# A change to a kernel

A Trainium2 kernel in raw Bass. Each change is traced through the code before it is run; then its result is given, and at the end why.

## The inputs

From the reference program:

~~~python
D_MODEL = 1024
BATCH = 1
SEQ = 256
DEPTH = 2
N_MIXERS = 2
N_A_LAYERS = (DEPTH + 1) // 2
N_B_LAYERS = DEPTH // 2
Q_BLOCK = 128
SB_HEADS = 16
SB_HEAD_DIM = D_MODEL // SB_HEADS
DSA_HEADS = 16
DSA_LATENT = 128
DSA_V_DIM = D_MODEL // DSA_HEADS
IDX_HEADS = 8
IDX_DIM = 64
TOPK_MAX = 256
DSA_IN = DSA_HEADS * DSA_LATENT + DSA_LATENT + IDX_HEADS * IDX_DIM + IDX_DIM + IDX_HEADS
NUM_BUCKETS = 32
MAX_DISTANCE = 128
FFN_DIM = 2816
CONV_W = 3
RMS_EPS = 1e-6
NEG = -1e30
DEPTH_2 = 1
MIX_WIDTH = D_MODEL
ATTN_HEAD_DIM = 64
ATTN_WIDTH = MIX_WIDTH // 2
ATTN_HEADS = ATTN_WIDTH // ATTN_HEAD_DIM
ATTN_KV_HEADS = ATTN_HEADS // 4
ATTN_KV_WIDTH = ATTN_KV_HEADS * ATTN_HEAD_DIM
WINDOW = 128
ATTN_BLOCK = 128
HGRN_KEY_DIM = 128
HGRN_WIDTH = MIX_WIDTH - ATTN_WIDTH
HGRN_HEADS = HGRN_WIDTH // HGRN_KEY_DIM
HGRN_VAL_DIM = HGRN_WIDTH // HGRN_HEADS
HGRN_KEY_WIDTH = HGRN_HEADS * HGRN_KEY_DIM
CHUNK = 64
IN_COLS = sum(IN_SPLITS)
CONV_WIDTH = 3
N_MOD = 6
EPS = 1e-6
def setup_inputs(seed=0):
    out = dict(first_inputs(seed))
    for name, value in second_inputs(seed + 1).items():
        if name != "x":
            out[name + "_2"] = value
    return out
def setup_inputs(seed=0):
    import zlib
    import numpy as np
    out = dict(_drawn_inputs(seed))
    spreads = {}
    factors = {'ada_b': 3.166,
     'norm_mix': 2.838,
     'dsa_q_norm': 8.0,
     'dsa_k_norm': 8.0,
     'ffn_conv_b': 8.0,
     'mix_norm_g_2': 4.412,
     'b_in_2': 4.715,
     'attn_sinks_2': 64.0,
     'attn_out_g_2': 27.07,
     'hgrn_lb_logits_2': 8.0,
     'hgrn_out_g_2': 8.0,
     'ffn_norm_g_2': 3.934,
     'conv_b_2': 22.126}
    for name, (base, spread) in spreads.items():
        noise = np.random.default_rng([zlib.crc32(name.encode()), seed]).standard_normal(out[name].shape)
        drawn = base * np.exp(spread * noise) if base else spread * noise
        out[name] = __import__('jax').numpy.asarray(drawn.astype(out[name].dtype))
    for name, factor in factors.items():
        out[name] = (out[name] * factor).astype(out[name].dtype)
    return out
~~~

## The kernel

This version passes the check below. Parts that the changes do not touch are left out, as marked.

~~~python
from contextlib import ExitStack
import numpy as np
import concourse.bass as bass
from concourse import mybir
F32 = mybir.dt.float32
BF16 = mybir.dt.bfloat16
I32 = mybir.dt.int32
ACT = mybir.ActivationFunctionType
ALU = mybir.AluOpType
AXX = mybir.AxisListType.X
T = 256
D = 1024
P = 128
KC = D // P
SLAB = 256
NSLOT = 6
# ... lines 17 to 23 left out
OUT_SLOTS = ((3, 4, 5, 2), (3, 4, 5, 2), (2, 3, 4, 5))
# ... lines 25 to 48 left out
class Count:
    def __init__(self, by=1):
        self.by, self.n = by, 0
    def next(self, k=1):
        self.n += k
        return self.value()
    def value(self, ago=0):
        return self.by * (self.n - ago)
# ... lines 57 to 63 left out
def build(nc, A, out):
    es = ExitStack()
    with es:
        def sb(name, shape, dt=F32):
            return es.enter_context(nc.sbuf_tensor(name, shape, dt))
        sems = {}
        def sem(name, by=1):
            s = es.enter_context(nc.semaphore(name))
            sems[name] = (s, by)
            return s
# ... lines 74 to 76 left out
        hT = sb("hT", [P, KC, T])
# ... lines 78 to 85 left out
        NROW = 7
        ffn_work = sb("ffn_work", [P, 3, 2, T])
        prow = ffn_work.rearrange("p a b t -> p (a b t)")[:, 0:(NROW + 1) * P].rearrange("p (r n) -> p r n", r=NROW + 1)
        pcol = sb("pcol", [P, NROW * P])
        cond = sb("cond", [P, 2 * KC])
# ... lines 91 to 105 stand in the diff
        vtok = sb("vtok", [P, 2, T])
        att_work = sb("att_work", [P, 8, 384])
        shift_rows = att_work.rearrange("p h n -> p (h n)")[:, 0:3 * SLAB].rearrange("p (s n) -> p s n", s=3)
        esp, prob = att_work[:, 0:4, :], att_work[:, 4:8, :]
        wi_rows = sb("wi_rows", [P, T])
# ... lines 111 to 156 left out
        PS = es.enter_context(nc.psum_tensor("PS", [P, 8, 512], F32))
        unit_full = [sem(f"unit_full{u}") for u in range(4)]
        unit_read = [sem(f"unit_read{u}") for u in range(4)]
        slot_loaded = [sem(f"slot_loaded{s}", 16) for s in range(NSLOT)]
        slot_used = [sem(f"slot_used{s}") for s in range(NSLOT)]
# ... lines 162 to 185 left out
        h_ready = sem("h_ready")
        mod_ready = sem("mod_ready")
        dve_step = sem("dve_step")
        act_step = sem("act_step")
        conv_ready = sem("conv_ready")
# ... lines 191 to 197 stand in the diff
        rel_ready = sem("rel_ready")
        rel_stored = sem("rel_stored", 16)
        bias_loaded = sem("bias_loaded", 16)
        lat_ready = sem("lat_ready")
        kw_ready = sem("kw_ready")
# ... lines 203 to 290 left out
        def sb_slot(i, s):
            return s + (3 if i == 1 else 0)
# ... lines 293 to 295 left out
        def _(sp):
            bk = Book(sems)
            def slot_free(s):
                c = bk(f"slot_used{s}")
                if c.n:
                    sp.wait_ge(slot_used[s], c.value())
                c.next()
            def load(s, dst, src):
                sp.dma_start(dst, src).then_inc(slot_loaded[s], 16)
            def load_ada(l, n, ks=range(KC)):
                for k in ks:
                    c = bk(f"ada_used{k}")
                    if c.n:
                        sp.wait_ge(ada_used[k], c.value())
# ... lines 310 to 325 left out
            def load_ffn(l, first=0):
                if not first:
                    load_ffn_step(l, 0, 0)
                for n in range(10):
                    load_ffn_step(l, n + 1, 3 - 3 * (n % 2))
                    if l == 0 and n == 4:
                        sp.wait_ge(rel_ready, 1)
# ... lines 333 to 337 left out
            def load_rows(group, loaded):
                for t, row, n, rows_of in group:
                    sp.dma_start(prow[row:row + n, t, :], rows_of).then_inc(loaded, 16)
# ... lines 341 to 351 left out
            sp.dma_start(slot[0][:, 0:4, :], kslab(sb_w_in)[:, 0:4, 0:SLAB]).then_inc(first_half_loaded, 16)
# ... lines 353 to 357 left out
            sp.dma_start(rel_rows[:, :], A["rel_bias"][:, :]).then_inc(small_loaded, 16)
            sp.dma_start(uv_w[:, :, :], A["dsa_w_uv"][0].rearrange("h l v -> l h v")).then_inc(small_loaded, 16)
# ... lines 360 to 395 left out
            sp.wait_ge(rel_stored, 16)
            sp.wait_ge(mods_full, 6)
# ... lines 398 to 411 left out
            sp.wait_ge(mixed_ready, 1)
            g = A["final_norm_g_2"]
            sp.dma_start(final_g[:, :], bass.AP(tensor=g.tensor, offset=g.offset, ap=[[0, P], [1, D]])).then_inc(final_loaded, 16)
            load_ffn(2, 1)
            for n in range(4):
                tt, lo = n // 2, n % 2 * 512
                sp.wait_ge(o_ready, n + 1)
                sp.dma_start(out[0, tt * P:(tt + 1) * P, lo:lo + 512],
                             oT[:, 2 * n:2 * n + 2, :].rearrange("p c t -> p (c t)")).then_inc(out_stored, 16)
            sp.wait_ge(out_stored, 64)
        @block.gpsimd
        def _(pool):
            def step(ins):
                step.n += 1
                ins.then_inc(pool_step, 1)
                pool.wait_ge(pool_step, step.n)
            step.n = 0
            step(pool.memset(ident[:, :], 0.0))
            pool.affine_select(out=ident[:, :], in_=ident[:, :], compare_op=ALU.not_equal, fill=1.0,
# ... lines 431 to 437 stand in the diff
                                        base=-32 * n, pattern=[[-1, 32]], channel_multiplier=1))
            step(pool.memset(quarter[:, :], 0.0))
            for n in range(4):
# ... lines 441 to 449 stand in the diff
            step(pool.memset(causal, 0.0))
            for lo in (0, T):
                last = pool.affine_select(out=causal[:, lo:lo + P], in_=causal[:, lo:lo + P], compare_op=ALU.is_ge, fill=NEG,
                                          base=0, pattern=[[-1, P]], channel_multiplier=1)
            last.then_inc(causal_ready, 1)
            pool.wait_ge(rel_cols_ready, 1)
            step(pool.memset(rel_dist[:, :], NEG))
            for b, near, far in bucket_ranges():
                last = pool.tensor_copy(rel_dist[:, T - 1 - far:T - near],
                                        rel_cols[:, b:b + 1].to_broadcast([H, far - near + 1]))
            last.then_inc(rel_ready, 1)
            for x in range(5):
                n = 64 >> x
                step(pool.memset(same_b[:, x, :], 1.0))
                v = same_b[:, x, :].rearrange("p (b w) -> p b w", w=n)
                step(pool.affine_select(out=v, in_=v, compare_op=ALU.is_ge, fill=0.0, base=0,
                                        pattern=[[-n, P // n], [0, n]], channel_multiplier=1))
                step(pool.affine_select(out=v, in_=v, compare_op=ALU.is_ge, fill=0.0, base=n - 1,
                                        pattern=[[n, P // n], [0, n]], channel_multiplier=-1))
                step(pool.affine_select(out=same_b[:, x, :], in_=same_b[:, x, :], compare_op=ALU.is_ge, fill=0.0, base=0,
                                        pattern=[[1, P]], channel_multiplier=-1))
            step(pool.memset(band_b[:, :], 0.0))
            for lo, op, cm in ((0, ALU.is_ge, 1), (P, ALU.is_gt, -1), (T, ALU.is_ge, 1)):
                last = pool.affine_select(out=band_b[:, lo:lo + P], in_=band_b[:, lo:lo + P], compare_op=op, fill=NEG,
                                          base=0, pattern=[[-cm, P]], channel_multiplier=cm)
            last.then_inc(band_ready, 1)
        @block.tensor
        def _(pe):
            bk = Book(sems)
            mm = pe.matmul
            def fill(u):
                c = bk(f"unit_full{u}")
                if c.n:
                    pe.wait_ge(unit_read[u], c.value())
                return c.next()
            def arrived(s, k=1):
                pe.wait_ge(slot_loaded[s], bk(f"slot_loaded{s}").next(k))
            def was_read(u, ago=0):
                pe.wait_ge(unit_read[u], bk(f"unit_full{u}").value(ago))
            def mods(v, u):
                c = bk("mods_full")
                if c.n:
                    pe.wait_ge(mods_read, c.value())
# ... lines 493 to 508 left out
            def shift_products():
                pe.wait_ge(shift_ready, 1)
                for s, (bank, at) in enumerate(((6, 0), (7, 0), (6, T))):
                    if s == 2:
                        pe.wait_ge(rows_ready, 1)
                    for k in range(KC):
# ... lines 515 to 517 left out
                        if s and k == 0:
                            last.then_inc(slot_used[s - 1], 1)
# ... lines 520 to 531 left out
            def mods_taken():
                pe.wait_ge(mods_read, bk("mods_full").value())
            def norm(parts, bank=4, free_slot=None):
                for c in range(KC):
# ... lines 536 to 538 left out
                    last = mm(PS[32 * q:32 * q + 32, bank, 0:T], ones[:, 0:32], hT[:, c, :], start=c < 4, stop=c >= 4,
                              skip_group_check=True)
                    if c == 0 and free_slot is not None:
                        last.then_inc(slot_used[free_slot], 1)
# ... lines 543 to 546 left out
            def norm_sum(bank):
                pe.wait_ge(part_ready, bk("part_ready").next())
                mm(PS[:, bank, 0:T], ones[:, :], part_sum[:, :], start=True, stop=True).then_inc(stat_full, 1)
# ... lines 550 to 558 left out
            def project(bank, s, m, x, first_frees=None, half=0, by_chunk=False):
                for k in range(KC):
                    if by_chunk:
                        pe.wait_ge(h_ready, bk("h_ready").next())
                    last = mm(PS[:, bank, half * T:half * T + T], slot[s][:, k, m * P:(m + 1) * P], x[:, k, :],
                              start=k == 0, stop=k == KC - 1)
                    if k == 0 and first_frees is not None:
                        last.then_inc(slot_used[first_frees], 1)
                return last
            def project_raw(bank, s, m, first_frees=None, by_chunk=False, total=None, total_at=2, n=P):
                for k in range(KC):
                    if by_chunk:
                        pe.wait_ge(xg_ready, bk("xg_ready").next())
                    if k == total_at and total is not None:
                        norm_sum(total)
                    last = mm(PS[0:n, bank, 0:T + 1], slot[s][:, k, m * P:m * P + n], xg[:, k, 0:T + 1],
                              start=k == 0, stop=k == KC - 1)
                    if k == 0 and first_frees is not None:
                        last.then_inc(slot_used[first_frees], 1)
# ... lines 578 to 586 stand in the diff
                        if frees is not None:
# ... lines 588 to 598 stand in the diff
                    if not done:
                        arrived(OUT_SLOTS[l][n])
                        if not second(l, n):
                            fill(OUT_UNITS[l][n])
                    last = out_products(l, n, range(done, KC), frees=OUT_SLOTS[l][n - 1] if n else None)
                    if n == 3 or not second(l, n + 1):
                        last.then_inc(unit_full[OUT_UNITS[l][n]], 1)
                    if n == 2 and after is not None:
                        after()
            def ffn(l):
                a_cnt = [bk("act_ready0"), bk("act_ready1")]
                def up(j_odd, g, gate_frees=None, by_chunk=False):
                    fill(2 + j_odd)
                    last = project(4 + 2 * j_odd, g, j_odd, hT, first_frees=gate_frees, by_chunk=by_chunk)
                    if j_odd:
                        last.then_inc(slot_used[g], 1)
                    project(5 + 2 * j_odd, g + 1, j_odd, hT).then_inc(unit_full[2 + j_odd], 1)
                def down(j_odd, g, start=False, stop=False, first_frees=None):
                    if l < 2:
                        pe.wait_ge(act_ready[j_odd], a_cnt[j_odd].next())
                    else:
                        was_read(2 + j_odd)
                    w = slot[g + 2].rearrange("p k n -> p (k n)")
                    for c in range(KC):
                        last = mm(PS[:, c // 2, (c % 2) * T:(c % 2) * T + T],
                                  w[:, j_odd * D + c * P:j_odd * D + (c + 1) * P], act[:, j_odd, :],
                                  start=start and c % 2 == 0, stop=stop, skip_group_check=True)
                        if c == 0 and first_frees is not None:
                            last.then_inc(slot_used[first_frees], 1)
# ... lines 628 to 632 left out
                def step(g, old, first=False, vec=None):
                    arrived(g)
                    arrived(g + 1)
                    up(0, g, by_chunk=first)
                    down(1, old).then_inc(act_used[1], 1)
                    up(1, g, gate_frees=old + 2)
                    if vec is not None:
                        was_read(2)
                        mods(vec, 2)
                    arrived(g + 2)
                    down(0, g, first_frees=g + 1).then_inc(act_used[0], 1)
                def up_raw(j_odd):
                    fill(2 + j_odd)
                    last = project_raw(4 + 2 * j_odd, 0, j_odd, by_chunk=not j_odd,
                                       first_frees=None if j_odd else OUT_SLOTS[l][-1])
                    if j_odd:
                        last.then_inc(slot_used[0], 1)
# ... lines 650 to 661 left out
                down(0, 0, start=True, first_frees=1).then_inc(act_used[0], 1)
# ... lines 663 to 670 left out
            pe.transpose(PS[:, 0, 0:2 * KC], prow[0:2 * KC, NROW, :], ident[0:2 * KC, 0:2 * KC]).then_inc(unit_full[0], 1)
# ... lines 672 to 683 left out
            for t in range(2):
                n = tile_rows[t]
                last = pe.transpose(PS[:, 0, t * P:t * P + n], prow[0:n, t, :], ident[0:n, 0:n])
            last.then_inc(unit_full[0], 1)
            was_read(2)
            pe.wait_ge(consts_ready, 1)
            def idle_products(n):
                for _ in range(n):
                    mm(PS[:, 5, 0:T], ident[:, :], ident[:, 0:1].to_broadcast([P, T]), start=True, stop=True)
            for k in range(KC):
                pe.wait_ge(ada_loaded[k], 16)
                acc = ada_slot[k].rearrange("p (c j) -> p c j", c=KC)
                for n in range(4):
                    last = mm(PS[32 * n:32 * n + 32, 6, T:2 * T], cond[:, k:k + 1].to_broadcast([P, 32]),
                              acc[:, :, 32 * n:32 * n + 32], start=k == 0, stop=k == KC - 1, skip_group_check=True)
# ... lines 699 to 710 left out
            def sb_query(i):
                arrived(sb_slot(i, 0))
                fill(0)
                project(0, sb_slot(i, 0), 0, hT)
                project(1, sb_slot(i, 0), 1, hT).then_inc(unit_full[0], 1)
# ... lines 716 to 722 stand in the diff
                fill(2)
                for tt in range(2):
                    for k in range(KC):
                        mm(PS[:, 4 + tt, 0:SLAB], oT[:, k, tt * P:(tt + 1) * P], slot[2][:, k, :], start=k == 0, stop=False)
            def sb_value(i):
                s = sb_slot(i, 2)
                arrived(s)
                fill(1)
                for tt in range(2):
                    for k in range(KC):
                        last = mm(PS[:, 2 + tt, 0:SLAB], hT[:, k, tt * P:(tt + 1) * P], slot[s][:, k, :],
                                  start=k == 0, stop=k == KC - 1)
                        if i and tt == 0 and k == 0:
                            last.then_inc(slot_used[sb_slot(i, 1)], 1)
                last.then_inc(unit_full[1], 1)
            def sb_scores(i):
                if i == 0:
                    was_read(0)
                    was_read(1)
                    mods_taken()
# ... lines 743 to 777 stand in the diff
                            h, lo = 2 * m + e, 64 * e
                            last = mm(PS[lo:lo + 64, 2 * u + m, lo_t:T], vtok[:, tt, h * 64:h * 64 + 64],
                                      prob[:, h, lo_p:hi_p], start=tt == 0, stop=tt == 1, skip_group_check=True)
                last.then_inc(unit_full[u], 1)
            for s in range(2):
# ... lines 783 to 791 left out
            shift_products()
            for i in range(4):
                sb_scores(i)
                if i < 3:
# ... lines 796 to 812 stand in the diff
                    was_read(0)
                    mods(2, 0)
                elif i == 2:
                    pe.wait_ge(small_loaded, 16 * N_SMALL_DMAS)
                    fill(0)
                    for t in range(2, NROW):
                        n = tile_rows[t]
                        pe.transpose(PS[:, (t - 2) // 4, (t - 2) % 4 * P:(t - 2) % 4 * P + n], prow[0:n, t, :],
                                     ident[0:n, 0:n])
                    pe.transpose(PS[0:H, 1, 384:384 + NBUCKET], rel_rows[:, :], ident[0:NBUCKET, 0:NBUCKET])\
                        .then_inc(unit_full[0], 1)
            was_read(2)
            out_projection(0, started=(6, 6, 6), after=lambda: mods(4, 2))
            ffn(0)
            def mixer_begin(n=P):
                fill(0)
                project_raw(0, 3, 0, by_chunk=True, first_frees=2)
                was_read(3)
                mods(4, 3)
                was_read(2)
# ... lines 833 to 837 left out
            project(2, 4, 0, hT, first_frees=3, by_chunk=True)
            project(3, 4, 1, hT).then_inc(unit_full[1], 1)
            arrived(5)
            fill(2)
            project(4, 5, 0, hT, first_frees=4)
            project(5, 5, 1, hT).then_inc(unit_full[2], 1)
# ... lines 844 to 860 left out
            for tt in range(2):
                last = pe.transpose(PS[:, 6, tt * IH:(tt + 1) * IH], wi_rows[64:64 + IH, tt * P:(tt + 1) * P],
                                    ident[64:64 + IH, 64:64 + IH])
                if tt == 0:
                    last.then_inc(slot_used[5], 1)
# ... lines 866 to 872 left out
            mm(PS[:, 4, 0:T], ones[:, :], k_sq[:, :], start=True, stop=True).then_inc(unit_full[2], 1)
# ... lines 874 to 876 left out
            def project_q(p):
# ... lines 878 to 881 left out
                project(2 * u + 1, p % 2, 1, hT).then_inc(unit_full[u], 1)
# ... lines 883 to 906 left out
            def turn_sums(p):
                pe.wait_ge(qsum_ready, p + 1)
                pe.transpose(PS[:, 2 if p == 1 else 3, P:2 * P], q_sum, ident[:, :]).then_inc(qturn_full, 1)
            def turn(p, frees=None):
# ... lines 911 to 913 left out
                for e in range(2):
                    for n in range(3):
                        last = pe.transpose(PS[:, 6 + e, n * P:(n + 1) * P], esp[:, 2 * b + e, n * P:(n + 1) * P],
                                            ident[:, :])
                        if frees is not None and e == 0 and n == 0:
                            last.then_inc(slot_used[frees], 1)
# ... lines 920 to 994 left out
            def window_scores(kv, frees):
                for m in range(2):
                    fill(2 + m)
                    for lo_t, hi_t, q_lo, hi_k in ((0, P, 0, P), (P, 384, P, T)):
                        for e in range(2):
# ... lines 1000 to 1002 left out
                            if frees is not None:
                                last.then_inc(slot_used[frees], 1)
                                frees = None
                    for e in range(2):
                        last = mm(PS[:, 4 + 2 * m + e, 0:384], ident_b[:, :], band_b[:, :], start=False, stop=True,
                                  skip_group_check=True)
                    last.then_inc(unit_full[2 + m], 1)
            def window_turn(frees):
                for m in range(2):
                    pe.wait_ge(p_ready, bk("p_ready").next())
                    fill(2 + m)
                    for e in range(2):
                        for n in range(3):
                            last = pe.transpose(PS[:, 4 + 2 * m + e, n * P:(n + 1) * P],
                                                esp[:, 2 * m + e, n * P:(n + 1) * P], ident[:, :])
                            if frees is not None:
                                last.then_inc(slot_used[frees], 1)
                                frees = None
                    last.then_inc(unit_full[2 + m], 1)
            def window_mix(kv, u, frees=None):
# ... lines 1023 to 1025 left out
                for m in range(2):
                    for lo_p, hi_p, lo_t, tt in ((0, T, 0, 0), (T, 384, P, 1)):
                        for e in range(2):
# ... lines 1029 to 1031 left out
                            if frees is not None:
                                last.then_inc(slot_used[frees], 1)
                                frees = None
# ... lines 1035 to 1117 left out
        def _(act_e):
# ... lines 1119 to 1123 left out
            def link(ins):
                ins.then_inc(act_step, 1)
                act_e.wait_ge(act_step, bk("act_step").next())
            def root(dst, ps):
                full(2)
                link(act_e.activation(dst, ps, ACT.Ln, bias=eps_col[:, :]))
                act_e.activation(dst, dst, ACT.Exp, scale=-0.5).then_inc(unit_read[2], 1)
            def norm_root(bank):
# ... lines 1132 to 1134 left out
                act_e.activation(rstd[:, :], rstd[:, :], ACT.Exp, scale=-0.5).then_inc(rstd_ready, 1)
# ... lines 1136 to 1140 left out
            def squares(c, k):
                act_e.activation(hT[:, c:c + k, :], xT[:, c:c + k, :], ACT.Square, scale=D ** -0.5).then_inc(sq_ready, 1)
            def norm_raw(units):
                act_e.wait_ge(gain_ready, bk("gain_ready").next())
                for n in range(4):
                    if not (n and units[n - 1] == units[n]):
                        skip(units[n])
                        act_e.wait_ge(unit_read[units[n]], bk(f"unit_full{units[n]}").value())
# ... lines 1149 to 1153 left out
            def norm_mixer():
                for n in range(4):
                    if n % 2 == 0:
                        act_e.wait_ge(x_part_ready, bk("x_part_ready").next())
                    else:
                        act_e.wait_ge(unit_read[n // 2], bk(f"unit_full{n // 2}").value())
                    for c in (2 * n, 2 * n + 1):
                        act_e.activation(xg[:, c, 0:T], xT[:, c, :], ACT.Copy, scale=gain[:, c:c + 1]).then_inc(xg_ready, 1)
# ... lines 1162 to 1184 left out
            for u in (1, 2):
                full(u)
                act_e.activation(xT[:, 4 * u - 4:4 * u, :].rearrange("p (b i) t -> p b (i t)", b=2),
                                 PS[:, 2 * u:2 * u + 2, :], ACT.Copy).then_inc(unit_read[u], 1)
            skip(0)
            act_e.wait_ge(unit_read[2], bk("unit_full2").value())
# ... lines 1191 to 1195 left out
            for s, (bank, at) in enumerate(((6, 0), (7, 0), (6, T))):
                act_e.wait_ge(rows_full, s + 1)
                act_e.activation(shift_rows[:, s, :], PS[:, bank, at:at + SLAB], ACT.Copy).then_inc(rows_ready, 1)
            def sb_query():
                full(0)
                act_e.activation(qT[:, :, :], PS[:, 0:2, 0:T], ACT.Copy, scale=0.125).then_inc(unit_read[0], 1)
            sb_query()
            for c in range(KC):
                act_e.activation(hT[:, c, :], oT[:, c, :], ACT.Identity, bias=mod[:, c:c + 1]).then_inc(h_ready, 1)
            skip(1)
            skip(2)
# ... lines 1207 to 1224 stand in the diff
                    skip(1, 2)
                else:
                    skip(2)
                if i == 2:
                    skip(0)
# ... lines 1230 to 1234 left out
            act_e.activation(fm[:, 1:3, :], PS[:, 2:4, 0:T], ACT.Copy).then_inc(unit_read[1], 1)
# ... lines 1236 to 1239 left out
            def read_v(tt):
                full(0)
                act_e.activation(vals[:, tt, :].rearrange("p (b n) -> p b n", b=2), PS[:, 0:2, :], ACT.Copy)\
# ... lines 1243 to 1264 left out
            def take_sums(p):
                act_e.wait_ge(qsum_full, p + 1)
                act_e.activation(q_sum, PS[:, 2 if p == 1 else 3, 0:P], ACT.Copy).then_inc(qsum_ready, 1)
# ... lines 1268 to 1283 left out
            def read_p(p):
                b = p % 2
                full(3)
                act_e.activation(prob[:, 2 * b:2 * b + 2, :], PS[:, 6:8, 0:384], ACT.Copy).then_inc(unit_read[3], 1)
# ... lines 1288 to 1316 left out
            def decays(n):
                size = LEVELS[n]
                act_e.wait_ge(diff_ready, n + 1)
                if not size:
                    act_e.activation(decayed[n][:, :], decay[n % 3], ACT.Exp)
                    act_e.activation(decayed[n + 1][:, :], decay[n % 3], ACT.Exp, scale=-1.0).then_inc(decay_ready, 1)
                elif size == P:
                    b, e = (x.rearrange("p (h t) -> p h t", h=HH) for x in (hb, decay[0]))
                    act_e.activation(e[:, :, 0:P], e[:, :, 0:P], ACT.Exp, scale=-1.0)
                    act_e.activation(e[:, :, P:T], b[:, :, P:T], ACT.Exp).then_inc(decay_ready, 1)
                else:
                    e = decay[n % 3].rearrange("p (n w) -> p n w", w=2 * size)
                    act_e.activation(e[:, :, 0:size], e[:, :, 0:size], ACT.Exp, scale=-1.0)
                    act_e.activation(e[:, :, size:2 * size], e[:, :, size:2 * size], ACT.Exp).then_inc(decay_ready, 1)
# ... lines 1331 to 1350 left out
            act_e.wait_ge(unit_read[1], bk("unit_full1").value())
# ... lines 1352 to 1374 left out
            act_e.activation(cross, PS[:, 0, :], ACT.Copy).then_inc(unit_read[0], 1)
# ... lines 1376 to 1409 left out
        def _(dve):
# ... lines 1411 to 1415 left out
            def link(ins):
                ins.then_inc(dve_step, 1)
                dve.wait_ge(dve_step, bk("dve_step").next())
            def ada(l, n, ks):
                cbase = KC if l == 2 else 0
                dst = ada_acc[:, bass.ds(n * D, D)]
                for k in ks:
                    dve.wait_ge(ada_loaded[k], bk(f"ada_loaded{k}").next())
                    c = cond[:, cbase + k:cbase + k + 1]
                    if k == 0:
                        ins = dve.tensor_scalar(dst, ada_slot[k][:, :], c, None, ALU.mult)
                    else:
                        dve.wait_ge(ada_used[k - 1], bk(f"ada_used{k - 1}").value())
                        ins = dve.scalar_tensor_tensor(dst, ada_slot[k][:, :], c, dst, ALU.mult, ALU.add)
                    bk(f"ada_used{k}").next()
                    ins.then_inc(ada_used[k], 1)
# ... lines 1432 to 1473 left out
            def sum_after_ffn():
# ... lines 1475 to 1480 left out
                add_squares(part_sum[:, :], hT[:, 0, :], hT[:, 1, :]).then_inc(part_ready, 1)
# ... lines 1482 to 1506 left out
            def ffn(l):
# ... lines 1508 to 1520 left out
                def chunk(j, odd, g_ps=None, v_ps=None):
# ... lines 1522 to 1527 left out
                    if both and c.n:
                        dve.wait_ge(act_ready[odd], c.value())
                    for dst, ps, off in parts:
                        dve.tensor_scalar(dst, ps[:, 0:T], dcol(f"conv2_{l}", j + off), dcol(f"convb_{l}", j + off),
                                          ALU.mult, ALU.add).then_inc(dve_step, 1)
                        st.next()
                    for n, (dst, ps, off) in enumerate(parts):
                        dve.wait_ge(dve_step, st.value(len(parts) - 1))
                        dve.scalar_tensor_tensor(dst[:, 1:T], ps[:, 0:T - 1], dcol(f"conv1_{l}", j + off), dst[:, 1:T],
                                                 ALU.mult, ALU.add).then_inc(dve_step, 1)
                        st.next()
                    for n, (dst, ps, off) in enumerate(parts):
                        dve.wait_ge(dve_step, st.value(len(parts) - 1 - n))
# ... lines 1541 to 1543 left out
                def product(odd, normalised=False):
                    dve.wait_ge(silu_ready, bk("silu_ready").next())
                    c = bk(f"act_used{odd}")
                    if c.n:
                        dve.wait_ge(act_used[odd], c.value())
                    c.next()
                    if normalised and not both:
                        dve.scalar_tensor_tensor(act[:, odd, :], raw[:, odd, 1, :], cc[:, 2 * odd + 1:2 * odd + 2],
                                                 sg[:, odd, :], ALU.add, ALU.mult).then_inc(unit_read[2 + odd], 1)
# ... lines 1553 to 1555 left out
                    else:
                        bk(f"act_ready{odd}").next()
                        dve.wait_ge(unit_read[2 + odd], bk(f"unit_full{2 + odd}").value())
# ... lines 1559 to 1586 left out
                for c in range(KC):
                    if c % 4 == 0:
                        dve.wait_ge(down_part, bk("down_part").next())
                    elif c % 4 == 2:
                        dve.wait_ge(unit_full[c // 4], bk(f"unit_full{c // 4}").value())
# ... lines 1592 to 1618 left out
            link(dve.scalar_tensor_tensor(gain[:, 0:KC], mod[:, KC:2 * KC], 1.0, col("norm_mix0", 0, KC), ALU.add, ALU.mult))
# ... lines 1620 to 1623 left out
            ada(0, 0, range(KC))
            dve.wait_ge(mods_full, bk("mods_full").next())
            vector_sum(7, 0, mods_read).then_inc(shift_ready, 1)
            def sb_key():
                full(1)
                dve.tensor_copy(kT[:, :, :], PS[:, 2:4, 0:T]).then_inc(unit_read[1], 1)
            def sb_value():
                full(1)
                dve.tensor_copy(vtok[:, :, :], PS[:, 2:4, 0:T]).then_inc(unit_read[1], 1)
            skip(0)
            sb_key()
            full(2)
            dve.tensor_copy(vtok[:, :, :], PS[:, 4:6, 0:T]).then_inc(unit_read[2], 1)
            for i in range(4):
# ... lines 1638 to 1663 stand in the diff
                    full(0)
                    dve.tensor_copy(rel_cols[:, :], PS[0:H, 1, 384:384 + NBUCKET]).then_inc(rel_cols_ready, 1)
                    for t in range(2, NROW):
                        n = tile_rows[t]
                        ins = dve.tensor_copy(pcol[:, t * P:t * P + n],
# ... lines 1669 to 1680 left out
            dve.wait_ge(unit_read[0], bk("unit_full0").value())
            dve.tensor_scalar(fm[0:64, 5, :], wi_rows[0:64, :], cc[0:64, 1:2], None, ALU.add)
            dve.tensor_scalar(fm[64:128, 5, :], wi_rows[0:64, :], cc[0:64, 1:2], None, ALU.add)
            dve.tensor_scalar(wi_rows[64:64 + IH, :], wi_rows[64:64 + IH, :], cc[64:64 + IH, 1:2], None, ALU.add)\
                .then_inc(kw_ready, 1)
            dve.tensor_scalar(fm[:, 0, :], fm[:, 0, :], cc[:, 0:1], None, ALU.add).then_inc(lat_ready, 1)
# ... lines 1687 to 1695 left out
            dve.wait_ge(unit_read[3], bk("unit_full3").value())
# ... lines 1697 to 1700 left out
            for pair in range(IH // 2):
# ... lines 1702 to 1704 left out
                dve.wait_ge(unit_read[u], bk(f"unit_full{u}").value())
                for e in range(2):
                    h = 2 * pair + e
                    for tt, (lo, hi) in enumerate(segs):
                        r, w, acc = relu[:, m, e, lo:hi], wi_tok[:, tt, h:h + 1], isc[:, lo:hi]
                        if h:
                            dve.wait_ge(dve_step, st.value(1))
# ... lines 1712 to 1714 left out
                dve.wait_ge(dve_step, st.value())
# ... lines 1716 to 1733 left out
            def logits(p):
# ... lines 1735 to 1745 left out
                dve.wait_ge(unit_read[2], bk("unit_full2").value())
# ... lines 1747 to 1780 left out
            dve.tensor_tensor(lb[:, :], col("lb0", 0, HH), col("lb1", 0, HH), ALU.subtract).then_inc(lb_diff, 1)
# ... lines 1782 to 1789 left out
            dve.wait_ge(unit_read[0], bk("unit_full0").value())
# ... lines 1791 to 1794 left out
            hi_t = hgi.rearrange("p (t n) -> p t n", t=2)
# ... lines 1796 to 1977 left out
~~~

## The check

Each version is built for the chip and then run in the instruction-level simulator with its race detector on. The run must end, and the outputs must be finite and agree with the reference within bounds. A version can fail by a data race, a semaphore race, a deadlock, NaN or inf, wrong values, a read of memory that it has not written, or a refusal by the build. The simulator fills memory that was never written with NaN and refuses most reads of bytes that still belong to an earlier tile.

## Change 1, to the kernel above

~~~diff
--- before.py
+++ after.py
@@ -91,15 +91,14 @@
         ident = sb("ident", [P, P])
         ident_b = sb("ident_b", [P, P], BF16)
         eps_col = sb("eps_col", [P, 1])
-        ones = sb("ones", [P, P])
+        restart = sb("restart", [P, 2 * 384 + 4])
+        ones = restart[:, 2 * 384 + 4 - P:2 * 384 + 4]
         lane = sb("lane", [P, 32])
         quarter = sb("quarter", [P, P])
         part_sum = sb("part_sum", [P, T])
         q_sum = part_sum[:, 0:P]
         msum = sb("msum", [P, 2 * KC])
         cc = sb("cc", [P, 4])
-        neg_ones = sb("neg_ones", [P, P])
-        neg_tri = sb("neg_tri", [P, P])
         strict_b = sb("strict_b", [P, P], BF16)
         qT = sb("qT", [P, 2, T])
         kT = sb("kT", [P, 2, T])
@@ -191,7 +190,8 @@
         silu_ready = sem("silu_ready")
         act_ready = [sem(f"act_ready{b}") for b in range(2)]
         act_used = [sem(f"act_used{b}") for b in range(2)]
-        z_ready = [sem(f"z_clamped{m}") for m in range(2)]
+        log_ready = [sem(f"log_weight{m}") for m in range(2)]
+        weight_ready = [sem(f"weight_ready{m}") for m in range(2)]
         e_ready = [sem(f"log1p_ready{m}") for m in range(2)]
         small_loaded = sem("small_loaded", 16)
         rel_cols_ready = sem("rel_cols_ready")
@@ -431,7 +431,8 @@
                                base=0, pattern=[[-1, P]], channel_multiplier=1).then_inc(ident_ready, 1)
             pool.wait_ge(ident_ready, 1)
             step(pool.tensor_copy(ident_b[:, :], ident[:, :]))
-            step(pool.memset(ones[:, :], 1.0))
+            step(pool.memset(restart[:, :], 1.0))
+            step(pool.memset(restart[:, 0:2 * 384].rearrange("p (e n) -> p e n", e=2)[:, :, 0:384:T], 0.0))
             step(pool.memset(lane[:, :], 0.0))
             for n in range(4):
                 step(pool.affine_select(out=lane[:, :], in_=lane[:, :], compare_op=ALU.not_equal, fill=1.0,
@@ -441,9 +442,6 @@
                 step(pool.affine_select(out=quarter[:, :], in_=quarter[:, :], compare_op=ALU.not_equal, fill=1.0,
                                         base=-32 * n, pattern=[[0, P]], channel_multiplier=1))
             step(pool.memset(eps_col[:, :], EPS))
-            step(pool.memset(neg_ones[:, :], -1.0))
-            step(pool.affine_select(out=neg_tri[:, :], in_=neg_ones[:, :], compare_op=ALU.is_ge, fill=0.0,
-                                    base=0, pattern=[[-1, P]], channel_multiplier=1))
             step(pool.memset(strict_b[:, :], 0.0))
             pool.affine_select(out=strict_b[:, :], in_=strict_b[:, :], compare_op=ALU.is_gt, fill=NEG,
                                base=0, pattern=[[1, P]], channel_multiplier=-1).then_inc(consts_ready, 1)
@@ -578,9 +576,9 @@
                 return last
             def second(l, n):
                 return 1 if n and OUT_UNITS[l][n - 1] == OUT_UNITS[l][n] else 0
-            def out_products(l, n, chunks, frees=None):
+            def out_products(l, n, chunks, frees=None, blocks=(0, 1)):
                 half = second(l, n)
-                for m in range(2):
+                for m in blocks:
                     for k in chunks:
                         last = mm(PS[:, 2 * OUT_UNITS[l][n] + m, half * T:half * T + T], slot[OUT_SLOTS[l][n]][:, k, m * P:(m + 1) * P],
                                   oT[:, k, :], start=k == 0 and not half, stop=k == KC - 1, skip_group_check=True)
@@ -588,11 +586,11 @@
                             last.then_inc(slot_used[frees], 1)
                             frees = None
                 return last
-            def out_start(l, n, chunks, frees=None):
+            def out_start(l, n, chunks, frees=None, blocks=(0, 1)):
                 arrived(OUT_SLOTS[l][n])
                 if not second(l, n):
                     fill(OUT_UNITS[l][n])
-                out_products(l, n, range(chunks), frees=frees)
+                out_products(l, n, range(chunks), frees=frees, blocks=blocks)
             def out_projection(l, started=(), after=None):
                 for n in range(len(OUT_SLOTS[l])):
                     done = started[n] if n < len(started) else 0
@@ -716,7 +714,7 @@
             def sb_key(i):
                 arrived(sb_slot(i, 1))
                 fill(1)
-                project(2, sb_slot(i, 1), 0, hT)
+                project(2, sb_slot(i, 1), 0, hT, first_frees=sb_slot(i, 0))
                 project(3, sb_slot(i, 1), 1, hT).then_inc(unit_full[1], 1)
             def sb_value_unshifted():
                 arrived(2)
@@ -743,35 +741,31 @@
                     h_wait()
                 for m in range(2):
                     fill(2 + m)
-                    for lo_t, hi_t, lo_k in ((0, T, 0), (T, T + P, P)):
+                    for lo, hi, tt in ((0, P, 0), (P, 384, 1)):
                         for e in range(2):
-                            b, lo = 4 + 2 * m + e, 64 * e
-                            last = mm(PS[:, b, lo_t:hi_t], kT[lo:lo + 64, m, lo_k:lo_k + P], qT[lo:lo + 64, m, lo_k:T],
-                                      start=lo_k == 0, stop=False, skip_group_check=True)
-                            if m == 0 and e == 0 and lo_k == 0:
+                            b, c = 4 + 2 * m + e, 64 * e
+                            last = mm(PS[:, b, lo:hi], qT[c:c + 64, m, tt * P:(tt + 1) * P], kT[c:c + 64, m, 0:hi - lo],
+                                      start=tt == 0, stop=False, skip_group_check=True)
+                            if m == 0 and e == 0 and tt == 0:
                                 last.then_inc(slot_used[sb_slot(i, 2)], 1)
                     for e in range(2):
                         b = 4 + 2 * m + e
                         diagonal = PS[:, b, :].rearrange("p (x t) -> p x t", x=4)[:, 0:3:2, :]
-                        last = mm(diagonal, ident_b[:, :], strict_b[:, :].unsqueeze(1).to_broadcast([P, 2, P]),
+                        last = mm(diagonal, strict_b[:, :], ident_b[:, :].unsqueeze(1).to_broadcast([P, 2, P]),
                                   start=False, stop=True, skip_group_check=True)
                     last.then_inc(unit_full[2 + m], 1)
-            def sb_suffix(frees):
-                for m in range(2):
-                    fill(2 + m)
-                    for e in range(2):
-                        b, h = 4 + 2 * m + e, 2 * m + e
-                        first = mm(PS[:, b, 0:T + P], neg_tri[:, :], esp[:, h, 0:T + P], start=False, stop=False,
-                                   skip_group_check=True)
-                        if m == 0 and e == 0 and frees is not None:
-                            first.then_inc(slot_used[frees], 1)
-                        last = mm(PS[:, b, P:T], neg_ones[:, :], esp[:, h, T:T + P], start=False, stop=True,
-                                  skip_group_check=True)
-                    last.then_inc(unit_full[2 + m], 1)
+            def sb_turn(m):
+                fill(2 + m)
+                pe.wait_ge(weight_ready[m], bk(f"weight_ready{m}").next())
+                for e in range(2):
+                    for n in range(3):
+                        last = pe.transpose(PS[:, 4 + 2 * m + e, n * P:(n + 1) * P], esp[:, 2 * m + e, n * P:(n + 1) * P],
+                                            ident[:, :])
+                last.then_inc(unit_full[2 + m], 1)
             def sb_mix(u=0):
                 fill(u)
                 for m in range(2):
-                    if u == 0:
+                    if u != 2 + m:
                         was_read(2 + m)
                     for lo_p, hi_p, lo_t, tt in ((0, T, 0, 0), (T, T + P, P, 1)):
                         for e in range(2):
@@ -796,17 +790,17 @@
                     if i == 2:
                         mods_taken()
                     sb_query(i + 1)
+                    sb_key(i + 1)
+                    sb_turn(0)
+                    sb_turn(1)
+                    sb_value(i + 1)
+                    sb_mix()
                 else:
                     out_start(0, 0, 6)
-                sb_suffix(sb_slot(i + 1, 0) if i < 3 else None)
-                if i < 3:
-                    sb_key(i + 1)
-                    sb_mix()
-                    sb_value(i + 1)
-                else:
-                    out_start(0, 1, 6)
-                    was_read(2)
-                    was_read(3)
+                    out_start(0, 1, 6, blocks=(0,))
+                    sb_turn(0)
+                    out_products(0, 1, range(6), blocks=(1,))
+                    sb_turn(1)
                     sb_mix(2)
                     out_start(0, 2, 6)
                 if i == 1:
@@ -1207,18 +1201,21 @@
             for i in range(4):
                 for m in range(2):
                     skip(2 + m)
-                    act_e.wait_ge(z_ready[m], bk(f"z_clamped{m}").next())
-                    buf = esp[:, 2 * m:2 * m + 2, :]
-                    last = act_e.activation(buf, buf, ACT.Exp)
+                    act_e.wait_ge(unit_read[2 + m], bk(f"unit_full{2 + m}").value())
+                    last = act_e.activation(prob[:, 2 * m:2 * m + 2, :], esp[:, 2 * m:2 * m + 2, :], ACT.Exp)
                 link(last)
                 for m in range(2):
-                    buf = esp[:, 2 * m:2 * m + 2, :]
+                    buf = prob[:, 2 * m:2 * m + 2, :]
                     act_e.activation(buf, buf, ACT.Ln, bias=1.0).then_inc(e_ready[m], 1)
                 if i < 3:
                     sb_query()
                 for m in range(2):
+                    act_e.wait_ge(log_ready[m], bk(f"log_weight{m}").next())
+                    buf = esp[:, 2 * m:2 * m + 2, :]
+                    act_e.activation(buf, buf, ACT.Exp).then_inc(weight_ready[m], 1)
+                for m in range(2):
                     full(2 + m)
-                    act_e.activation(prob[:, 2 * m:2 * m + 2, :], PS[:, 4 + 2 * m:6 + 2 * m, 0:384], ACT.Exp)\
+                    act_e.activation(prob[:, 2 * m:2 * m + 2, :], PS[:, 4 + 2 * m:6 + 2 * m, 0:384], ACT.Copy)\
                         .then_inc(unit_read[2 + m], 1)
                 if i < 3:
                     skip(0)
@@ -1638,26 +1635,25 @@
                 for m in range(2):
                     full(2 + m)
                     dve.tensor_scalar(esp[:, 2 * m:2 * m + 2, :], PS[:, 4 + 2 * m:6 + 2 * m, 0:384], 40.0, None, ALU.min)\
-                        .then_inc(z_ready[m], 1)
-                if i == 3:
-                    ada(0, 5, range(0, 2))
+                        .then_inc(unit_read[2 + m], 1)
+                ada(0, i + 2, range(0, 2))
                 for m in range(2):
+                    z, sp = (x[:, 2 * m:2 * m + 2, :].rearrange("p e n -> p (e n)") for x in (esp, prob))
                     dve.wait_ge(e_ready[m], bk(f"log1p_ready{m}").next())
-                    buf = esp[:, 2 * m:2 * m + 2, :]
-                    dve.tensor_tensor(buf, PS[:, 4 + 2 * m:6 + 2 * m, 0:384], buf, ALU.max).then_inc(unit_read[2 + m], 1)
+                    link(dve.tensor_tensor_scan(sp[:, ::-1], restart[:, 0:2 * 384], sp[:, ::-1], 0.0, ALU.mult, ALU.add))
+                    dve.tensor_tensor(z, z, sp, ALU.subtract).then_inc(log_ready[m], 1)
                     skip(2 + m)
                 if i < 3:
                     skip(0)
-                ada(0, i + 2, range(0 if i < 3 else 2, 5))
-                if i < 3:
                     sb_key()
+                ada(0, i + 2, range(2, 5))
                 u = 0 if i < 3 else 2
                 full(u)
                 dst = oT_flat[:, i * (2 * T):(i + 1) * (2 * T)].rearrange("p (c t) -> p c t", c=2)
                 dve.tensor_scalar(dst, PS[:, 2 * u:2 * u + 2, 0:T], 1.0, None, ALU.mult).then_inc(unit_read[u], 1)
-                ada(0, i + 2, range(5, KC))
                 if i < 3:
                     sb_value()
+                ada(0, i + 2, range(5, KC))
                 if i == 1:
                     mods(0, 2, 0)
                 elif i == 2:
~~~

### Trace

1. Hunks in order.
 - `ones` becomes columns 644:772 of a new `restart` [P, 772]. `neg_ones` and `neg_tri` go.
 - `z_ready` becomes `log_ready` and `weight_ready`.
 - Pool fills `restart` with 1.0, then zeroes a strided set of columns. The `neg_*` fills go.
 - `out_products` and `out_start` gain `blocks`.
 - `sb_key` frees `sb_slot(i, 0)`.
 - `sb_scores` puts queries on the partitions. `sb_suffix` becomes `sb_turn` (transposes, banks 4 to 7). The `sb_mix` wait changes.
 - The PE loop is reordered.
 - ACT: Exp from `esp` to `prob`, Ln in `prob`, Exp in `esp`, Copy into `prob`.
 - DVE: clamp, a reversed scan, a subtract; `ada`, `sb_key` and `sb_value` move.

2. `restart`: does the zeroing touch `ones`? The view (e=2, n=384) with `0:384:T` takes n = 0 and 256, so flat columns 0, 256, 384 and 640. `ones` starts at 772 − 128 = 644, so it stays 1.0. Both memsets are `step`s, each waited on, before the instruction that increments `consts_ready`. Growth is 3088 − 1536 = 1552 bytes per partition; the total cannot be formed.

3. Scores: `qT[c:c+64, m, tt*P:...]` is stationary and `kT[c:c+64, m, 0:hi-lo]` moves.
 - tt=0 gives 128 queries by keys 0..127 in columns 0:128. tt=1 gives queries 128..255 by keys 0..255 in columns 128:384.
 - `start=tt == 0` clears the whole bank's bits, so tt=1 overwrites clear columns, which matches what the Trainium skill's PSUM page says of `first_mm`. Row groups e=0 and e=1 write different banks (4+2m+e).
 - The mask covers columns 0:128 and 256:384, the two diagonal blocks. `strict_b` keeps 0 where column > row. As stationary against the identity it is transposed, so 0 stands where query > key. The identity is broadcast to [P, 2, P], 256 columns. Correct.

4. Scan: do the zeros fall on segment starts after reversal? Scan position j is flat column 767 − j. Positions 0..255 are e=1 columns 383..128, and 256..383 are columns 127..0. Positions 384..639 and 640..767 repeat this for e=0. The zeros at 0, 256, 384 and 640 restart exactly there.
 - The result is the inclusive sum of softplus over keys ≥ j, as the old `neg_tri` kept p ≥ n.
 - `z - sp` then gives the log weight. Masked entries have softplus 0 and z near −1e30, whose Exp is 0.
 - Both tensor inputs are in SBUF from partition 0, so they share a quadrant. The reversed operand is a step of −1 along the free dimension.

5. Clamp: the old code restored z above 40 with `ALU.max`. Now z = min(z, 40) and softplus(40) is 40, so z − softplus is still about 0. Earlier keys are suppressed by e^−40 instead of more, far below any bound. Exp(40) is about 2.4e17, finite, as before.

6. Who orders the first write of `prob` in trip i against `sb_mix(i-1)`? ACT waits `unit_read[2 + m]` at the scores' count. DVE gives that after `full(2+m)`, which the PE raises at the end of `sb_scores(i)`, after mix(i−1) in program order. The Trainium skill's TensorE page says matmuls complete in program order. The same chain protects `esp` from the transposes of trip i−1 when DVE writes the new clamp.

7. Inside a trip: ACT's Exp links before Ln, and Ln raises `e_ready[m]`. DVE links the scan, then subtracts and raises `log_ready[m]`. ACT's Exp on `esp` raises `weight_ready[m]`, PE transposes and raises `unit_full[2+m]`, and ACT copies into `prob`. DVE's read of `sp` precedes `log_ready`, so the copy cannot overtake it. The subtract's read of `esp` after the clamp is ordered through `unit_read`, ACT and `e_ready`.

8. Counts on unit 2 per trip i<3: scores is fill 1 and the DVE read is read 1; turn is fill 2 and the ACT read is read 2. DVE calls `full`, then `skip`; ACT calls `skip`, then `full`. They agree. In trip 0 of a fresh count this is 1 then 2; in trip 1, 3 then 4, shifted by earlier uses. Trip 3 adds mix(2): `fill(2)` waits for the turn's read, so m=0 needs no `was_read`. For m=1, `u != 3` gives `was_read(3)`.

9. Turn layout: blocks 0, 1 and 2 transpose to (keys 0..127, queries 0..127), (keys 0..127, queries 128..255) and (keys 128..255, queries 128..255). `sb_mix` reads 0:T with tt=0 and T:T+P with tt=1 into `lo_t` = P. It fits.

10. `vtok`, `kT` and `qT`: `sb_key(i+1)` fills unit 1, which waits for the previous value's copy, so `vtok` is ready before mix. `sb_value(i+1)` fills unit 1 again, which waits for the `kT` copy. `sb_mix` fills unit 0, which waits for `qT`. All precede `sb_scores(i+1)`. The DVE `sb_value` copy stands after `full(u)` for mix, so mix has finished with the old `vtok`.

11. Slots: the free of `sb_slot(i + 1, 0)` moves from the suffix to the first matmul of `sb_key(i+1)`, still after the query's products. Would an initial `sb_key(0)` add a free? That code is left out. However, ACT's first `sb_query` precedes every `h_ready`, so the first products cannot use `hT`, which `sb_key` reads; `sb_key(0)` is therefore not the route. `shift_products` frees slots 0 and 1 itself.

12. Deadlock: `ada(0, i + 2, range(0, 2))` now precedes the scan. Until `log_ready` the PE can still issue the query and key of i+1, whose first matmul frees the slot. Previously `ada` of chunks 0..4 preceded DVE's `sb_key`, so SP could not need value(i+1) for them. The exact SP order is left out; no cycle shows. Chunks 0:2, 2:5 and 5:8 total 8 in each trip.

13. Trip 3: `blocks=(0,)` then `(1,)` writes the two banks of one unit, each with its own k = 0 start; one `fill` and one `arrived` remain. The later projection resumes at chunk 6.

14. No fault is found in the printed lines. Uses of the deleted names or the full SBUF total in omitted lines cannot be checked. The riskiest new access is the overwriting of `prob` by Exp; `act_e.wait_ge(unit_read[2 + m], ...)` closes it. The forecast is a pass.

Verdict before the run: it passes the check (chance of passing: 84 in 100).

### Result

The version passed the check.

## Why change 1 passed

A near version deadlocked:

~~~text
DeadlockException: Deadlock detected!
simulate(): machine quiescent with 38 timeline(s) still parked — deadlock:
  Core 0: ACT waits for DVE, DVE waits for PE, PE waits for ACT.
  Core 0: ACT is stuck at I-4555 (EventSemaphore, just before kernel.py:1143): gain_ready (Sem149) is 0 and must be >= 1. DVE I-5364 (TensorScalarPtr, kernel.py:1439) would add 1, but comes 18 instructions after I-5336, 
~~~

From that version to this one:

~~~diff
--- before.py
+++ after.py
@@ -766,5 +766,6 @@
                 fill(u)
                 for m in range(2):
-                    was_read(2 + m)
+                    if u != 2 + m:
+                        was_read(2 + m)
                     for lo_p, hi_p, lo_t, tt in ((0, T, 0, 0), (T, T + P, P, 1)):
                         for e in range(2):
~~~

The tightest place is `sb_mix(2)` in trip 3. `fill(2)` first waits for every earlier use of unit 2 to be read, the turned weights included, and then `return c.next()` raises the expected count. A later `was_read(2)` would wait for a read of the mix itself, which `unit_full[2]` announces only at the end of `sb_mix`. The line `if u != 2 + m:` skips it for m=0, where `fill(2)` has already given the order, and keeps `was_read(3)` for m=1. For u=0 both waits stay.

The near version has the bare `was_read(2 + m)`. PE then stops inside the mix, DVE stops at `full(u)` with u=2 before its copy into `oT`, and ACT waits on `gain_ready`, which DVE raises later. Two links of the message's ring, ACT on DVE and DVE on PE, fit this directly. The third says that PE waits for ACT, while by the printed lines the read that PE lacks is DVE's copy; ACT raises `unit_read[2]` too, for other fills. The message as printed does not name the semaphore of PE's wait. The diff does: the guard removes only the `was_read(2)` of `sb_mix(2)`, and the version with the guard passes.

The kernel before the change avoided this with `if u == 0:` and with `was_read(2)` and `was_read(3)` placed before `sb_mix(2)`. The rule, never wait for the read of a fill before finishing that fill, comes from the code's `fill` and `was_read`.

On a chip. No chip run of this version is shown, and a pass in the simulator leaves that open.

The trace in hindsight. The forecast was right. Step 8 decided it: "`fill(2)` waits for the turn's read, so m=0 needs no `was_read`". Step 14 then named the `prob` overwrite as riskiest, not this guard.

Step 10 is false for two trips. "`sb_key(i+1)` fills unit 1, which waits for the previous value's copy": in trip 0 `vtok` is copied from banks 4 and 5 under `unit_read[2]`, so `fill(2)` in `sb_scores(0)` gives the order; trip 3 has no next `sb_key`, and DVE's clamp, issued after the copy, gives it.

Step 6 says that the PE raises `unit_full[2 + m]` at the end of `sb_scores(i)`; that line stands inside the loop over m, so unit 2 is announced before the products of m=1. Its conclusion holds, since both come after the earlier mix in program order.

Step 11 inferred the first key's route from partly left-out code. Step 13's "each with its own k = 0 start" rests on `OUT_UNITS`, left out. The pass settles the space doubt, and in the simulator the slot-count and SP-order doubts.

To carry over. When a product is moved into a unit whose earlier contents it also waits for, check whether the wait comes before or after the call that advances the expected count; after it, the wait asks for a read of the unfinished product.
